# A change to a kernel

A Trainium2 kernel in raw Bass. Each change is traced through the code before it is run; then its result is given, and at the end why.

## The inputs

From the reference program:

~~~python
D_MODEL = 1024
BATCH = 1
SEQ = 512
DEPTH = 1
MEM_LEN = 256
ATTN_HEADS = 16
ATTN_KV_HEADS = 4
HEAD_DIM = 64
WINDOW = 128
BLOCK = 128
SSD_EXPAND = 2
D_INNER = SSD_EXPAND * D_MODEL
SSD_HEAD_DIM = 64
SSD_HEADS = D_INNER // SSD_HEAD_DIM
SSD_GROUPS = 8
D_STATE = 128
CONV_K = 5
CHUNK = 128
X_HEADS = 4
X_HEAD_DIM = 128
D_FF = 4 * D_MODEL
EPS = 1e-6
Q_W = ATTN_HEADS * HEAD_DIM
KV_W = ATTN_KV_HEADS * HEAD_DIM
BC_W = SSD_GROUPS * D_STATE
XBC_W = D_INNER + 2 * BC_W
DT_W = 2 * SSD_HEADS
GATE_W = 2 * D_MODEL
OFF_K = Q_W
OFF_V = OFF_K + KV_W
OFF_Z = OFF_V + KV_W
OFF_XBC = OFF_Z + D_INNER
OFF_DT = OFF_XBC + XBC_W
OFF_GATE = OFF_DT + DT_W
D_IN_PROJ = OFF_GATE + GATE_W
CHUNK_2 = 64
ROPE_THETA = 10000.0
A_HEADS = 8
A_DK = 64
A_DV = 64
CONV_K_2 = 4
B_HEADS = 8
B_KV_HEADS = 2
B_HD = 64
IDX_HEADS = 8
IDX_HD = 64
TOPK_MAX = 256
N_GROUPS = 4
EXPERTS_PER_GROUP = 4
N_EXPERTS = N_GROUPS * EXPERTS_PER_GROUP
TOPK_IN_GROUP = 2
D_EXPERT = 256
A_QK_W = A_HEADS * A_DK
def setup_inputs(seed=0):
    out = dict(first_inputs(seed))
    for name, value in second_inputs(seed + 1).items():
        if name != "x":
            out[name + "_2"] = value
    return out
def setup_inputs(seed=0):
    import zlib
    import numpy as np
    out = dict(_drawn_inputs(seed))
    spreads = {}
    factors = {'attn_sink': 7.432,
     'conv_b': 2.708,
     'd_skip': 3.666,
     'norm_cross': 5.583,
     'norm_mem': 5.48,
     'b_gate_2': 5.098,
     'a_norm_g_2': 3.445,
     'b_router_group_2': 27.217,
     'b_router_expert_2': 12.046,
     'final_norm_g_2': 8.0,
     'norm_ffn': 3.907,
     'norm2_g_2': 3.138}
    for name, (base, spread) in spreads.items():
        noise = np.random.default_rng([zlib.crc32(name.encode()), seed]).standard_normal(out[name].shape)
        drawn = base * np.exp(spread * noise) if base else spread * noise
        out[name] = jnp.asarray(drawn.astype(out[name].dtype))
    for name, factor in factors.items():
        out[name] = (out[name] * factor).astype(out[name].dtype)
    return out
~~~

## The kernel

This version passes the check below. Parts that the changes do not touch are left out, as marked.

~~~python
from contextlib import ExitStack
import numpy as np
import concourse.bass as bass
from concourse import mybir
ALU = mybir.AluOpType
ACT = mybir.ActivationFunctionType
F32 = mybir.dt.float32
I32 = mybir.dt.int32
F32R = mybir.dt.float32r
AX = mybir.AxisListType
P = 128
T = 512
NT = T // P
D = 1024
# ... lines 15 to 18 left out
NEG = -1e30
MEM = 256
HEADS, KV_HEADS, HD = 16, 4, 64
D_INNER, SSD_HEADS, GROUPS, D_STATE, TAPS = 2048, 32, 8, 128, 5
GH = SSD_HEADS // GROUPS
# ... lines 24 to 29 stand in the diff
OFF_XBC = OFF_Z + D_INNER
OFF_DT = OFF_XBC + D_INNER + 2 * GROUPS * D_STATE
# ... lines 32 to 46 left out
class Pair:
    def __init__(self, tensor):
        self.hi, self.lo = tensor[:, 0], tensor[:, 1]
    def shaped(self, chunks, n):
        part = Pair.__new__(Pair)
        part.hi, part.lo = (t.rearrange("p a b -> p (a b)")[:, 0:chunks * n].rearrange("p (a b) -> p a b", a=chunks)
                            for t in (self.hi, self.lo))
        return part
class Core:
    def __init__(self, nc, ctx):
        self.nc, self.ctx = nc, ctx
        self.ps = ctx.enter_context(nc.psum_tensor("ps", [P, 8, BANK], F32))
# ... lines 59 to 61 left out
        self.arena = ctx.enter_context(nc.sbuf_tensor("arena", [P, self.arena_size], F32))
        self.arena_at = nc.sbuf_base - 4 * self.arena_size
        self.top = 0
        self.pairs = 0
        self.weights_at = self.arena_size - 4 * Project.SLOT
# ... lines 67 to 80 left out
    def semaphore(self, name):
        return self.ctx.enter_context(self.nc.semaphore(name))
    def take_pair(self, chunks, n):
        size = 2 * chunks * n
        self.top = -(-self.top // 8) * 8
        assert self.top + size <= self.arena_size, (self.top, size)
        t = self.nc.alloc_sbuf_tensor_at(f"pair_{self.pairs}", [P, 2, chunks, n], F32R,
                                         offset=self.arena_at + 4 * self.top)
        self.pairs += 1
        self.top += size
        return Pair(t)
    def pair_at(self, at, chunks, n):
        top, self.top = self.top, at
        pair = self.take_pair(chunks, n)
        self.top = top
# ... lines 96 to 99 left out
        for at in (hi_at, lo_at):
# ... lines 101 to 104 left out
        pair.hi, pair.lo = parts
# ... lines 106 to 110 left out
        pair.hi, pair.lo = rows[:, :, hi:hi + n], rows[:, :, lo:lo + n]
        return pair
    def take(self, *shape):
        n = int(np.prod(shape))
        assert self.top + n <= self.arena_size, (self.top, n)
        v = self.arena[:, self.top:self.top + n]
        self.top += n
        if len(shape) == 2:
            v = v.rearrange("p (a b) -> p a b", a=shape[0])
        elif len(shape) == 3:
            v = v.rearrange("p (a b c) -> p a b c", a=shape[0], b=shape[1])
        elif len(shape) == 4:
            v = v.rearrange("p (a b c d) -> p a b c d", a=shape[0], b=shape[1], c=shape[2])
        return v
# ... lines 125 to 130 left out
    def begin(self, eng, stage):
        if stage:
            for other in self.fence.values():
                eng.wait_ge(other, stage)
# ... lines 135 to 139 left out
    def __init__(self, kind, weights, act, kc, cols, slots, store, on="act", nt=T, needs=False, source=None,
                 follow=None, with_last=False, fresh=None, then=None, early=False):
        self.kind, self.weights, self.act, self.kc, self.cols = kind, weights, act, kc, cols
# ... lines 143 to 150 left out
        self.sem, self.base = sem, base
    def at(self, n):
        return self.sem, self.base + n
class Beside:
    def __init__(self, steps, costs=None, at=None, **engines):
        self.steps, self.engines, self.at = steps, engines, at
        self.done = dict.fromkeys(engines, 0)
        costs = costs or [1] * steps
        assert len(costs) == steps
        self.cost = sum(costs)
        self.begins = [sum(costs[:n]) for n in range(steps)]
    def due(self, part, total):
        if self.at:
            return sum(part >= at for at in self.at)
        return sum(begin * total < part * self.cost for begin in self.begins)
    def upto(self, name, eng, n):
        while name in self.engines and self.done[name] < min(n, self.steps):
            self.engines[name](eng, self.done[name])
            self.done[name] += 1
# ... lines 170 to 172 left out
    def __init__(self, core, jobs, repeat=1, start=None, params=None, lead=None, beside=None, between_loads=None,
                 banks=4, rests="dve"):
        self.BANKS, self.rests = banks, rests
        self.core, self.repeat, self.pair, self.start = core, repeat, core.weights, start
        self.next, self.ahead, self.source_ahead = None, 0, False
        assert core.top <= core.weights_at, core.top
        self.lead, self.beside, self.between_loads = lead or {}, beside, between_loads
# ... lines 180 to 234 left out
        core = self.core
# ... lines 236 to 268 left out
        core, n = self.core, self.width(k)
# ... lines 270 to 273 left out
        core, n = self.core, self.width(k)
# ... lines 275 to 313 left out
        core, nc = self.core, self.core.nc
        step = self.plan[k]
# ... lines 316 to 353 left out
        core, step = self.core, self.plan[k]
# ... lines 355 to 397 left out
        for k, step in enumerate(self.plan):
# ... lines 399 to 411 left out
        for k, step in enumerate(self.plan):
# ... lines 413 to 431 left out
def columns_of(w, kc, width, base=0, row0=0):
# ... lines 433 to 436 left out
        self.core, self.src, self.gain, self.root, self.whole, self.pair = core, src, gain, root, whole, pair
# ... lines 438 to 440 left out
    def begin(self):
        self.chunk0 = self.core.chunks
        self.core.chunks += DC
# ... lines 444 to 459 left out
        self.core, self.src, self.sq, self.scale, self.diag, self.small = core, src, sq, scale, diag, small
# ... lines 461 to 469 left out
        core = self.core
# ... lines 471 to 484 left out
        core = self.core
# ... lines 486 to 498 left out
        self.core, self.src, self.sq, self.moving, self.scale, self.diag = core, src, sq, moving, scale, diag
# ... lines 500 to 510 left out
        core = self.core
# ... lines 512 to 525 left out
        core = self.core
        squares, summed, var_ready, root_ready = core.norm_sems
        v, r, a = self.small
        sums = core.ps[:, 4, 0:2 * NT].rearrange("p (t n) -> p t n", n=2)
# ... lines 530 to 558 left out
def mixer_kernel(nc, IN, out, debug):
    with ExitStack() as ctx:
        core = Core(nc, ctx)
        ps = core.ps
        sem = core.semaphore
        core.norm_sems = [core.semaphore(n) for n in ("squares_ready", "squares_summed", "variance_ready", "root_ready")]
# ... lines 565 to 570 stand in the diff
        LE, GT, LT, GE = (core.take(P) for _ in range(4))
# ... lines 572 to 575 left out
        pieces, at = [], 0
# ... lines 577 to 593 left out
        core.top = -(-core.top // 8) * 8
# ... lines 595 to 604 left out
        def stage_load():
# ... lines 606 to 614 left out
            def pool(gp):
# ... lines 616 to 622 left out
                for m, cmp, mult in ((LE, ALU.is_ge, -1), (GT, ALU.is_gt, 1), (LT, ALU.is_gt, -1), (GE, ALU.is_ge, 1)):
                    gp.affine_select(out=m, in_=m, compare_op=cmp, fill=0.0, base=0,
                                     pattern=[[-mult, P]], channel_multiplier=mult)
# ... lines 626 to 636 left out
            def tensor(pe):
# ... lines 638 to 645 left out
                for t in range(PROWS):
                    mm = nc.tensor.transpose(ps[:, 0, t * P:(t + 1) * P], rows[:, t, :], core.ident)
# ... lines 648 to 653 stand in the diff
# ... lines 654 to 659 left out
            def vector(dve):
                for c in range(chunks):
                    dve.wait_ge(s_turned_to, base + c + 1)
# ... lines 663 to 684 left out
        def copy_store(dst, scale=1.0, per_slot=2):
# ... lines 686 to 718 left out
        def stage_attention():
# ... lines 720 to 725 left out
            W = 3 * P
# ... lines 727 to 731 left out
            S, PR, PT = 6, 3, 3
            s, pr, pt = core.take(S, W + 1), core.take(PR, W + 1), core.take(PT, W)
            U = HEADS * NT
            top, shift, total, den = (core.take(U) for _ in range(4))
            staged = core.take(2, T)
# ... lines 737 to 743 stand in the diff
                for half in range(2):
                    for copy in range(2):
                        ins = eng.tensor_tensor(keys[64 * copy:64 * copy + 64, 2 * u + half, copy, :],
# ... lines 747 to 880 left out
            def scalar(act, u):
# ... lines 882 to 899 left out
                if c is not None:
                    act.wait_ge(s_turned_to, attn_base + c + 1)
                    act.activation(qT[:, c, :], ps[:, 6, :], ACT.Copy).then_inc(attn_copied, 1)
            def park_store(eng, i, u, acc, r):
                m = 2 * i + u
                if m >= 2:
# ... lines 906 to 912 stand in the diff
                        sp.dma_start(gate_parked[:, m, :], staged[:, m % 2, :]).then_inc(s_gate_parked[m % 2], 16)
            core.top = beside_at
            gates = project([
# ... lines 916 to 921 stand in the diff
        def softplus(x, u, a, b, ready, base, act_too):
            r0, r1 = ready
            def vector(dve):
# ... lines 925 to 927 left out
                dve.wait_ge(r1, base + 1)
# ... lines 929 to 947 left out
            def scalar(act):
                act.wait_ge(r0, base + 1)
                act.activation(u, u, ACT.Exp).then_inc(r1, 1)
            return vector, scalar
        expert_signals, router_signals = [], []
        def stages_ssd(attnT, gate_a):
# ... lines 954 to 957 left out
            H = SSD_HEADS
            dt = core.take(2, NT, H)
            a = core.take(2, NT, H)
            into = core.take(2, NT, H)
            wst = core.take(2, NT, H)
# ... lines 963 to 977 stand in the diff
            hP = hP1
            core.top = merged_at
            wP = core.take_pair(2, DC * P)
            core.top = here
            def params(sp):
                core.begin(sp, before)
                sp.dma_start(bias.rearrange("p d h -> p (d h)"), broadcast(IN["dt_bias"], 2 * H)).then_inc(s_par, 16)
                sp.dma_start(alog.rearrange("p d h -> p (d h)"), broadcast(IN["a_log"], 2 * H)).then_inc(s_par, 16)
                sp.dma_start(dskip, broadcast(IN["d_skip"], H)).then_inc(s_par, 16)
            soft_v, soft_a = softplus(raw, u_, a_, b_, softplus_sems, 0, None)
            def decay_vector(dve, step):
# ... lines 989 to 994 left out
                if step == 1:
# ... lines 996 to 998 left out
                    dve.wait_ge(s_a, 1)
                    for d in range(2):
                        for c in range(NT):
# ... lines 1002 to 1030 stand in the diff
                    n = NT * H
                    for bank, masks in ((4, (LE, GE)), (5, (core.ones, core.ones)), (6, (GT, LT))):
# ... lines 1033 to 1038 stand in the diff
                    act.activation(gate_a[:, m, :], gate_a[:, m, :], ACT.Sigmoid).then_inc(gate_made, 1)
            def branch_store(eng, i, u, acc, r):
                m = 2 * i + u
                eng.wait_ge(gate_made, m + 1)
# ... lines 1043 to 1053 stand in the diff
            cv = core.take(4, T)
# ... lines 1055 to 1067 stand in the diff
            core.top = mark
            zt, y = (core.ring[:, 1, DC * GW + i * NT * GW:DC * GW + (i + 1) * NT * GW]
                     .rearrange("p (c n) -> p c n", c=NT) for i in range(2))
# ... lines 1071 to 1077 stand in the diff
                 "logits_shifted", "exponentials", "choices_made", "choice_sums_made", "slots_made",
# ... lines 1079 to 1082 left out
            (w_landed0, w_landed1, u_ready, u_copied, z_ready, z_stored, conv_ready, feat_ready, turned,
             tok_ready, xw_ready, st_ready, prev_ready, cb_ready, cb_read, am_ready, diff_ready, ex_ready, m_ready,
             y_ready, y_read, y_done, ss_ready, v_ready, root_ready, y_final, y_turned, y_stored, diag_done, pads_zeroed) = (
# ... lines 1086 to 1100 stand in the diff
            slot0 = core.ring[:, 0, :].rearrange("p (k n) -> p k n", k=DC)
            slot1 = core.ring[:, 1, 0:DC * GW].rearrange("p (k n) -> p k n", k=DC)
# ... lines 1103 to 1107 left out
            SUMS = (4, 6)
            def chunk_of(g, j):
                return (2 * g, 2 * g + 1, g + 2 * GROUPS, g + 3 * GROUPS)[j]
            def after(eng, s, value):
                if not isinstance(value, int) or value > 0:
                    eng.wait_ge(s, value)
            def columns(at, n):
                return slice(at, at + n) if isinstance(at, int) else bass.ds(at, n)
# ... lines 1116 to 1130 left out
            def ssd_sync(sp):
                def load_xbc(g):
                    after(sp, u_ready, g * 4)
                    for c, n, at in ((GW, D_STATE, OFF_B + g * D_STATE), (0, GW, OFF_XBC + g * GW),
                                     (GW + D_STATE, D_STATE, OFF_C + g * D_STATE)):
                        sp.dma_start(slot0[:, :, c:c + n], wv[:, :, columns(at, n)]).then_inc(w_landed0, 16)
# ... lines 1137 to 1151 stand in the diff
                    pe.wait_ge(w_split, g * 5 + (n + 1))
                    if n == 0:
                        after(pe, cb_read, g)
# ... lines 1155 to 1157 left out
                    for k in range(DC):
                        mm = product(nc, ps[:, bank, :], [t[:, k, :] for t in wt], [hP.hi[:, k, :], hP.lo[:, k, :]],
# ... lines 1160 to 1175 stand in the diff
                        for t in range(NT):
                            mm = nc.tensor.transpose(ps[:, 6 + j, t * P:(t + 1) * P], y[:, t, j * P:(j + 1) * P],
                                                     core.ident)
# ... lines 1179 to 1187 left out
                def front(g, turn_last):
# ... lines 1189 to 1199 left out
                    for c in range(NT):
                        t = slice(c * P, (c + 1) * P)
                        mm = nc.tensor.matmul(ps[:, 3, t], fT[:, 2, t], fT[:, 3, t], start=True, stop=True)
                    mm.then_inc(cb_ready, 1)
# ... lines 1204 to 1216 stand in the diff
                    sums(g, 1)
                def back(g, between):
                    for c in range(NT):
                        between(c)
                        if c + 1 < NT:
                            sums(g, 2 * c + 2)
                            sums(g, 2 * c + 3)
# ... lines 1224 to 1242 stand in the diff
                        features(0, n)
# ... lines 1244 to 1251 left out
            def ssd_scalar(act):
                def weights_hi(g, n):
                    src, hi, _ = weights_of(n)
# ... lines 1255 to 1261 left out
                    act.activation(hi, src, ACT.Copy).then_inc(w_hi, 1)
# ... lines 1263 to 1265 left out
                def copy_up(g, n):
                    act.wait_ge(u_ready, g * 4 + (n + 1))
                    after(act, conv_ready, g * 4)
                    act.activation(up[:, ORDER[n], PAD:PAD + T], ps[:, BANKS_X[n], :], ACT.Copy).then_inc(u_copied, 1)
# ... lines 1270 to 1279 left out
                def to_tokens(g):
                    for j in range(3):
                        act.wait_ge(turned, g * 3 + (j + 1))
                        src = ps[:, j, :].rearrange("p (t n) -> p t n", t=NT)
                        dst = xt[:, :, j * P:(j + 1) * P] if j < 2 else Bt
                        act.activation(dst, src, ACT.Copy).then_inc(tok_ready, 1)
                def silu_z(g):
                    for t in range(NT):
                        act.wait_ge(z_ready, g * 4 + (t // 2 * 2 + 2))
                        act.activation(zt[:, t, :], ps[:, 4 + t // 2, t % 2 * GW:(t % 2 + 1) * GW],
# ... lines 1290 to 1297 stand in the diff
                        act.wait_ge(ss_ready, g * 4 + (c - 1))
# ... lines 1299 to 1312 left out
                def store_y(g):
                    for j in range(2):
                        act.wait_ge(y_turned, g * 2 + (j + 1))
                        act.activation(chunk(ssdT, 2 * g + j).rearrange("p a t -> p (a t)"), ps[:, 6 + j, :], ACT.Copy,
                                       scale=chunk(col["ssd_norm"], 2 * g + j)).then_inc(y_stored, 1)
# ... lines 1318 to 1350 left out
            def per_head(t, g, d, c=None):
                if c is None:
                    return t[:, d, :, columns(g * GH, GH)].unsqueeze(3).to_broadcast([P, NT, GH, 64])
                return t[:, d, c, columns(g * GH, GH)].unsqueeze(2).to_broadcast([P, GH, 64])
            heads = lambda t: t.rearrange("p (r n) -> p r n", r=GH)
            def ssd_vector(dve):
                def weights_lo(g, n):
                    src, hi, lo = weights_of(n)
                    dve.wait_ge(w_hi, g * 5 + (n + 1))
                    dve.tensor_tensor(lo, src, hi.bitcast(F32), ALU.subtract).then_inc(w_split, 1)
# ... lines 1361 to 1363 left out
                def conv(g, n):
# ... lines 1365 to 1368 left out
                    for k in range(1, TAPS):
                        dve.drain()
                        ins = dve.scalar_tensor_tensor(out=cv[:, j, :], in0=up[:, j, k:k + T],
                                                       scalar=chunk(cw[:, k, :], m), in1=cv[:, j, :],
                                                       op0=ALU.mult, op1=ALU.add)
# ... lines 1374 to 1383 stand in the diff
                    adds = {}
                    for n in range(6):
                        adds[n // 3, n % 3] = ps[:, n // 2, (n % 2) * GW:(n % 2 + 1) * GW]
                    for d in range(2):
                        dve.tensor_copy(prev[:, d, (1, 2)[d], :], adds[d, 0])
                    for i in (1, 2):
                        steps = [(d, (i, 3 - i)[d], (i + 1, 2 - i)[d]) for d in range(2)]
                        dve.drain()
                        for d, c, to in steps:
                            dve.tensor_tensor(heads(prev[:, d, to, :]), heads(prev[:, d, c, :]),
                                              per_head(whole, g, d, c), ALU.mult)
                        dve.drain()
# ... lines 1396 to 1416 stand in the diff
                        dve.wait_ge(diag_done, g + 1)
# ... lines 1418 to 1423 left out
                        dve.tensor_tensor(y[:, c, :], ps[:, 7, 0:GW], xd[:, c, :], ALU.add).then_inc(y_read, 1)
# ... lines 1425 to 1431 left out
                        dve.tensor_tensor(y[:, c, :], y[:, c, :], zt[:, c, :], ALU.mult).then_inc(y_done, 1)
                        if c + 1 < NT:
                            between(c)
                def norm(g):
                    dve.wait_ge(ss_ready, g * 4 + 4)
                    dve.tensor_scalar(vv, ss, 1.0 / GW, EPS, ALU.mult, ALU.add).then_inc(v_ready, 1)
# ... lines 1438 to 1461 left out
                def last(g):
                    back(g, lambda n: None)
# ... lines 1464 to 1502 stand in the diff
            ssd = dict(sp=ssd_sync, pe=ssd_tensor, act=ssd_scalar, dve=ssd_vector, pool=ssd_pool)
# ... lines 1504 to 1512 left out
            def ring_free(sp, k):
                if k == 0:
                    sp.wait_ge(u_ready, 4 * GROUPS)
                if k == 2:
                    sp.wait_ge(z_ready, NT * GROUPS)
                if k == 3:
                    sp.wait_ge(y_turned, 2 * GROUPS)
# ... lines 1520 to 1542 left out
            def mem_tensor(pe, step):
# ... lines 1544 to 1736 left out
        def stages_second():
# ... lines 1738 to 1763 left out
            CV = 8
# ... lines 1765 to 1846 left out
            PLACES = (10, 26, 34, 40, 44) + tuple(range(48, 48 + 8 * (DC + 1), 8))
# ... lines 1848 to 1869 left out
            CONV = 27
# ... lines 1871 to 2037 left out
            FS = (10, 6, 7, 8, 9, 0, 1, 2, 3, 4, 5)
# ... lines 2039 to 2161 left out
            def index_tensor(pe, step):
# ... lines 2163 to 2374 left out
            S = core.take(4, P)
# ... lines 2376 to 2831 left out
        def stages_moe():
# ... lines 2833 to 2881 left out
            JOIN_BANKS = ((0, 1), (2, 3), (5, 6), (4, 7))
# ... lines 2883 to 3416 left out
        core.top = mark2
# ... lines 3418 to 3420 left out
        core.top = mark2 = core.top - DC * T
# ... lines 3422 to 3427 left out
        core.top = mark2
# ... lines 3429 to 3487 left out
~~~

## The check

Each version is built for the chip and then run in the instruction-level simulator with its race detector on. The run must end, and the outputs must be finite and agree with the reference within bounds. A version can fail by a data race, a semaphore race, a deadlock, NaN or inf, wrong values, a read of memory that it has not written, or a refusal by the build. The simulator fills memory that was never written with NaN and refuses most reads of bytes that still belong to an earlier tile.

## Change 1, to the kernel above

~~~diff
--- before.py
+++ after.py
@@ -24,6 +24,8 @@
 GW = D_INNER // GROUPS
 X_HEADS, XD = 4, 128
 D_FF = 4096
+RANK = 4 * GH
+ROW = 2 * GH * P + 2 * P
 OFF_K = HEADS * HD
 OFF_V = OFF_K + KV_HEADS * HD
 OFF_Z = OFF_V + KV_HEADS * HD
@@ -565,6 +567,7 @@
         core.scaled, core.scaled_count = core.semaphore("norm_scaled"), 0
         TILES = EXPERTS + 2 * T // P - 1
         normed_rows = nc.dram_tensor("normed_rows", (T, D), F32, kind="Internal").ap()
+        decay_rows = nc.dram_tensor("decay_rows", (GROUPS * NT * RANK, ROW), F32, kind="Internal").ap()
         expert_results = nc.dram_tensor("expert_results", ((TILES - 1) * P, D), F32, kind="Internal").ap()
         core.ident = core.take(P)
         core.ones = core.take(P)
@@ -648,6 +651,7 @@
                 mm.then_inc(s_turned, 1)
             return dict(sp=sync, pool=pool, dve=vector, act=scalar, pe=tensor)
         s_turned_to = sem("activations_turned")
+        s_rows, s_frame = sem("sink_landed_then_decay_rows_stored"), sem("distances_then_decay_row_frame_made")
         turns = [0]
         def turn(src, dst, chunks, nt=T):
             base = turns[0]
@@ -737,7 +741,7 @@
             beside_at = core.top
             core.top = above
             w = IN["w_in"][0]
-            s_sink, s_dist, attn_copied = sem("sink_landed"), sem("distances_made"), sem("mixed_rows_turned_copied")
+            s_sink, s_dist, attn_copied = s_rows, s_frame, sem("mixed_rows_turned_copied")
             def k_store(eng, i, u, acc, r):
                 if u == 0:
                     eng.wait_ge(s_dist, 1)
@@ -906,7 +910,27 @@
                     eng.wait_ge(s_gate_parked[m % 2], 16 * (m // 2))
                 return eng.activation(staged[:, m % 2, :], acc, ACT.Copy)
             act0 = core.stored["act"]
+            frame = core.arena[0:RANK, core.weights_at - ROW:core.weights_at]
+            def frame_pool(gp):
+                rates, ones_at = frame[:, 0:2 * GH * P], frame[:, 2 * GH * P:ROW]
+                gp.memset(rates, 0.0)
+                gp.memset(ones_at, 1.0)
+                gp.drain()
+                blocks = rates.rearrange("p (d r l) -> p d r l", d=2, r=GH)
+                for part in (2, 3):
+                    gp.affine_select(out=blocks, in_=blocks, compare_op=ALU.not_equal, fill=1.0, base=-part * GH,
+                                     pattern=[[0, 2], [-1, GH], [0, P]], channel_multiplier=1)
+                    gp.drain()
+                gp.affine_select(out=ones_at, in_=ones_at, compare_op=ALU.is_ge, fill=0.0, base=2 * GH - 1,
+                                 pattern=[[0, 2 * P]], channel_multiplier=-1)
+                gp.drain().then_inc(s_frame, 1)
             def store_gates(sp, k):
+                if k == 6:
+                    sp.wait_ge(s_frame, 2)
+                    for n in range(4):
+                        whole = decay_rows.rearrange("(n k) x -> k n x", k=RANK)
+                        sp.dma_start(whole[:, n * GROUPS:(n + 1) * GROUPS, :],
+                                     frame.unsqueeze(1).to_broadcast([RANK, GROUPS, ROW])).then_inc(s_rows, 16)
                 for m in ((2 * k - 12, 2 * k - 11) if k < 8 else range(4, 8)):
                     if m >= 0:
                         sp.wait_ge(core.unit_stored["act"], act0 + m + 1)
@@ -916,6 +940,7 @@
                 Job("features", columns_of(w, DC, 256, OFF_GATE + D), hP1, DC, 256, 4, park_store),
                 Job("features", columns_of(w, DC, 256, OFF_GATE), hP1, DC, 256, 4, copy_store(gate))],
                 beside=Beside(U + 7, pe=tensor, dve=vector, act=scalar), between_loads=store_gates, banks=3)
+            gates["pool"] = frame_pool
             core.top = above_q
             return first, gates, qT, gate
         softplus_sems = sem("softplus_arg"), sem("softplus_exp")
@@ -963,15 +988,22 @@
             whole = core.take(2, NT, H)
             bias, alog = core.take(2, H), core.take(2, H)
             dskip = core.take(H)
-            a_parts, strict = core.take_pair(1, 2 * NT * H), core.take_pair(1, P)
+            one_diag, shut = core.take_pair(1, P), core.take_pair(1, P)
             after_dt = core.top
             raw = dt_raw
             u_, a_, b_ = (core.take(NT * 2 * H) for _ in range(3))
+            log_dt = core.take(NT, 2 * H)
+            row_parts = [core.take(T) for _ in range(4)]
+            rounded = [nc.alloc_sbuf_tensor_at(f"decay_row_part_{n}", [P, T], F32R,
+                                               offset=core.arena_at + 4 * (core.top - (4 - n) * T)) for n in range(4)]
+            after_rows = core.top
             core.top = after_dt
             raw4 = raw.rearrange("p (c d h) -> p c d h", c=NT, d=2)
             s_par, s_a, s_exp, s_a_ready, s_sums = (
-                sem(n) for n in ("ssd_parameters_landed", "a_log_exp", "decay_exp",
-                                 "log_decays_ready", "decay_sums_ready"))
+                sem(n) for n in ("ssd_parameters_landed", "a_log_exp_then_row_parts_of_act", "decay_exp_then_odd_rows_landed",
+                                 "log_decays_ready_then_row_parts_of_dve", "decay_sums_ready"))
+            row_hi, row_lo, turn_hi, turn_lo = range(4)
+            forward, backward = slice(0, H), slice(H, 2 * H)
             before = len(stages)
             parked = nc.dram_tensor("parked", (P, DC, T), F32, kind="Internal").ap()
             here = core.top
@@ -1002,29 +1034,50 @@
                             ins = dve.scalar_tensor_tensor(out=a[:, d, c, :], in0=dt[:, d, c, :], scalar=-1.0,
                                                            in1=alog[:, d, :], op0=ALU.mult, op1=ALU.mult)
                     ins.then_inc(s_a_ready, 1)
-                if step == 2:
-                    dve.wait_ge(s_a, 2)
-                    dve.tensor_tensor(a_parts.lo[:, 0, :], a.rearrange("p d c h -> p (d c h)"), a_parts.hi[:, 0, :].bitcast(F32),
-                                      ALU.subtract)
+                    dve.tensor_scalar(log_dt.rearrange("p c h -> p (c h)"), raw, 1e-30, None, ALU.max).then_inc(s_a_ready, 1)
                 if step == 3:
                     dve.wait_ge(s_exp, 1)
                     dve.tensor_tensor(wst, wst, dt, ALU.mult)
+                if step == 5:
+                    sums = ps[:, 7, :]
+                    dve.wait_ge(s_a, 3)
+                    dve.tensor_tensor(rounded[row_lo][forward, :], sums[forward, :],
+                                      rounded[row_hi][forward, :].bitcast(F32), ALU.subtract)
+                    dve.scalar_tensor_tensor(out=rounded[row_lo][backward, :], in0=sums[backward, :], scalar=-1.0,
+                                             in1=rounded[row_hi][backward, :].bitcast(F32), op0=ALU.mult, op1=ALU.subtract)
+                    dve.wait_ge(s_a, 4)
+                    dve.scalar_tensor_tensor(out=row_parts[turn_lo][forward, :], in0=sums[forward, :], scalar=-1.0,
+                                             in1=row_parts[turn_lo][forward, :], op0=ALU.mult, op1=ALU.add)
+                    dve.tensor_tensor(row_parts[turn_lo][backward, :], sums[backward, :], row_parts[turn_lo][backward, :],
+                                      ALU.add).then_inc(s_a_ready, 1)
+                    dve.wait_ge(s_a, 5)
+                    dve.tensor_tensor(rounded[turn_lo][0:2 * H, :], row_parts[turn_lo][0:2 * H, :],
+                                      rounded[turn_hi][0:2 * H, :].bitcast(F32), ALU.subtract).then_inc(s_a_ready, 1)
             def decay_scalar(act, step):
                 if step == 0:
                     act.wait_ge(s_par, 48)
                     act.activation(alog, alog, ACT.Exp).then_inc(s_a, 1)
                     soft_a(act)
                 if step == 2:
-                    act.activation(strict.hi[:, 0, :], GT, ACT.Copy)
-                    act.activation(strict.lo[:, 0, :], LT, ACT.Copy)
-                    act.wait_ge(s_a_ready, 1)
-                    act.activation(a_parts.hi[:, 0, :], a.rearrange("p d c h -> p (d c h)"), ACT.Copy).then_inc(s_a, 1)
+                    act.activation(one_diag.hi[:, 0, :], core.ident, ACT.Copy)
+                    act.activation(shut.hi[:, 0, :], GT, ACT.Copy, scale=NEG)
+                    act.activation(shut.lo[:, 0, :], LT, ACT.Copy, scale=NEG)
+                    act.wait_ge(s_a_ready, 2)
+                    act.activation(log_dt.rearrange("p c h -> p (c h)"), log_dt.rearrange("p c h -> p (c h)"), ACT.Ln)\
+                        .then_inc(s_a, 1)
                 if step == 3:
                     act.wait_ge(s_sums, 1)
                     flat = lambda t: t.rearrange("p d c h -> p (d c h)")
                     act.activation(flat(into), ps[:, 4, 0:2 * NT * H], ACT.Exp)
                     act.activation(flat(whole), ps[:, 5, 0:2 * NT * H], ACT.Exp)
                     act.activation(flat(wst), ps[:, 6, 0:2 * NT * H], ACT.Exp).then_inc(s_exp, 1)
+                if step == 5:
+                    act.wait_ge(s_sums, 2)
+                    act.activation(rounded[row_hi][forward, :], ps[forward, 7, :], ACT.Copy)
+                    act.activation(rounded[row_hi][backward, :], ps[backward, 7, :], ACT.Copy, scale=-1.0).then_inc(s_a, 1)
+                    act.activation(row_parts[turn_lo][0:2 * H, :], ps[0:2 * H, 4, :], ACT.Copy).then_inc(s_a, 1)
+                    act.wait_ge(s_a_ready, 3)
+                    act.activation(rounded[turn_hi][0:2 * H, :], row_parts[turn_lo][0:2 * H, :], ACT.Copy).then_inc(s_a, 1)
             def decay_tensor(pe, step):
                 if step == 2:
                     pe.wait_ge(s_a_ready, 1)
@@ -1033,6 +1086,15 @@
                         for d in range(2):
                             mm = nc.tensor.matmul(ps[:, bank, d * n:(d + 1) * n], masks[d],
                                                   a[:, d].rearrange("p c h -> p (c h)"), start=True, stop=True)
+                    mm.then_inc(s_sums, 1)
+                if step == 4:
+                    pe.wait_ge(s_exp, 1)
+                    pe.wait_ge(s_a, 2)
+                    for d, (where, mask) in enumerate(((forward, LE), (backward, LT))):
+                        for c in range(NT):
+                            nc.tensor.matmul(ps[where, 7, c * P:(c + 1) * P], a[:, d, c, :], mask, start=True, stop=True)
+                    for c in range(NT):
+                        mm = nc.tensor.transpose(ps[0:2 * H, 4, c * P:(c + 1) * P], log_dt[:, c, :], core.ident)
                     mm.then_inc(s_sums, 1)
             def gates_scalar(act):
                 for m in range(DC):
@@ -1043,11 +1105,11 @@
                 return eng.tensor_tensor(merged[:, m, :], acc, gate_a[:, m, :], ALU.mult)
             gate_made = sem("gates_made")
             dve0 = core.stored["dve"]
-            core.top = after_dt + 3 * NT * 2 * H
+            core.top = after_rows
             branch = project([Job("features", columns_of(IN["w_attn_branch"][0], DC, 256), None, DC, 256, 4, branch_store,
                                   on="dve", source=attnT)],
                              params=params, lead=dict(act=gates_scalar),
-                             beside=Beside(4, pe=decay_tensor, act=decay_scalar, dve=decay_vector))
+                             beside=Beside(6, pe=decay_tensor, act=decay_scalar, dve=decay_vector))
             core.top = after_dt
             PAD = TAPS // 2
             up = core.take(4, T + 2 * PAD)
@@ -1055,13 +1117,15 @@
             fT = core.take(4, T)
             xt = core.take(NT, GW)
             Bt = core.take(NT, D_STATE)
-            xw = core.take(4, NT, GW)
+            xw = core.take(2, NT, GW)
             xd = core.take(NT, GW)
             prev = core.take(2, NT, GW)
-            cb = core.take(2, NT, P)
-            am = [core.take_pair(1, GH * P) for _ in range(2)]
-            ex = core.take(2, GH * P)
-            M = xw[:, 2:4].rearrange("p a c n -> p (a c n)").rearrange("p (a n) -> p a n", a=4)
+            cb = core.take(NT, P)
+            ex = core.take(2, 2, GH * P)
+            M = core.take(2, GH * P)
+            core.top = -(-core.top // 8) * 8
+            row_in = core.take(2, ROW)
+            row = nc.alloc_sbuf_tensor_at("decay_row_slots", [P, 2, ROW], F32R, offset=core.arena_at + 4 * (core.top - 2 * ROW))
             off = core.take(2, GW)
             junk = core.take(2, GW)
             ss, vv, rr, aa = (core.take(NT) for _ in range(4))
@@ -1071,7 +1135,7 @@
             later = dict(zip(
                 ("xbc_ready", "xbc_copied", "z_ready", "z_stored", "conv_ready", "features_ready", "turned",
                  "tokens_ready", "weighted_ready", "chunk_states_ready", "states_ready", "cb_ready", "cb_read",
-                 "steps_ready", "sums_ready", "decays_ready", "mixers_ready", "y_ready", "y_read", "y_gated",
+                 "even_rows_landed", "sums_ready", "decays_ready", "mixers_ready", "y_ready", "y_read", "y_gated",
                  "squares_ready", "variance_ready", "root_ready", "y_normed", "y_turned", "y_stored",
                  "diagonal_made", "weights_hi_made", "weights_split", "pads_zeroed"),
                 ("logits_made", "tokens_turned", "rows_normed", "stream_copied", "constants_made",
@@ -1086,15 +1150,16 @@
                 sem(f"ssd_{n}" + (f"_then_expert_{later[n]}" if n in later else "")) for n in (
                     "xbc_weights_landed", "z_weights_landed", "xbc_ready", "xbc_copied", "z_ready",
                     "z_stored", "conv_ready", "features_ready", "turned", "tokens_ready", "weighted_ready",
-                    "chunk_states_ready", "states_ready", "cb_ready", "cb_read", "steps_ready", "sums_ready",
+                    "chunk_states_ready", "states_ready", "cb_ready", "cb_read", "even_rows_landed", "sums_ready",
                     "decays_ready", "mixers_ready", "y_ready", "y_read", "y_gated", "squares_ready", "variance_ready",
                     "root_ready", "y_normed", "y_turned", "y_stored", "diagonal_made", "pads_zeroed"))
+            row_landed = [am_ready, s_exp]
             split_before = core.slots
             w_hi, w_split = (sem(f"ssd_{n}_then_expert_{later[n]}") for n in ("weights_hi_made", "weights_split"))
             expert_signals.extend(Signal(s, GROUPS * n) for s, n in (
                 (u_ready, 4), (u_copied, 4), (z_ready, 4), (z_stored, 4), (conv_ready, 4), (feat_ready, 4), (turned, 3),
-                (tok_ready, 3), (xw_ready, 4), (st_ready, 1), (prev_ready, 1), (cb_ready, 1), (cb_read, 1),
-                (am_ready, 8), (diff_ready, 8), (ex_ready, 8), (m_ready, 8), (y_ready, 4), (y_read, 4), (y_done, 4),
+                (tok_ready, 3), (xw_ready, 2), (st_ready, 1), (prev_ready, 1), (cb_ready, 1), (cb_read, 1),
+                (am_ready, 32), (diff_ready, 8), (ex_ready, 8), (m_ready, 4), (y_ready, 4), (y_read, 4), (y_done, 4),
                 (ss_ready, 4), (v_ready, 1), (root_ready, 1), (y_final, 1), (y_turned, 2), (y_stored, 2),
                 (diag_done, 1), (w_hi, 5), (w_split, 5)))
             wv = w.rearrange("(k p) n -> p k n", p=P)
@@ -1137,15 +1202,49 @@
                 def load_z(g):
                     after(sp, z_ready, g * 4)
                     sp.dma_start(slot1, wv[:, :, columns(OFF_Z + g * GW, GW)]).then_inc(w_landed1, 16)
+                def load_rows(g, c):
+                    if c >= 2:
+                        sp.wait_ge(diff_ready, g * 8 + (2 * c - 2))
+                    else:
+                        after(sp, diff_ready, g * 8 + (2 * c - 2))
+                    src = decay_rows[columns((g * NT + c) * RANK, RANK), :]
+                    sp.dma_start(row_in[0:RANK, c % 2, :], src).then_inc(row_landed[c % 2], 16)
+                def store_rows():
+                    sp.wait_ge(s_a, 5)
+                    sp.wait_ge(s_a_ready, 4)
+                    sp.wait_ge(s_rows, 16 + 64)
+                    group, chunk_of_rows = NT * RANK * ROW, RANK * ROW
+                    for d in range(2):
+                        for c in range(NT):
+                            t = slice(c * P, (c + 1) * P)
+                            heads_at = slice(d * H, (d + 1) * H)
+                            for n in range(2):
+                                at = c * chunk_of_rows + n * GH * ROW + d * GH * P
+                                sp.dma_start(bass.AP(decay_rows.tensor, at, [[group, GROUPS], [ROW + P, GH], [1, P]]),
+                                             row_parts[(row_hi, row_lo)[n]][heads_at, t]).then_inc(s_rows, 16)
+                                at = c * chunk_of_rows + (2 + n) * GH * ROW + 2 * GH * P + d * P
+                                sp.dma_start(bass.AP(decay_rows.tensor, at, [[group, GROUPS], [ROW, GH], [1, P]]),
+                                             row_parts[(turn_hi, turn_lo)[n]][heads_at, t]).then_inc(s_rows, 16)
+                    sp.wait_ge(s_rows, 16 + 64 + 32 * 16)
                 sp.wait_ge(core.split, split_before)
                 load_xbc(0)
                 load_z(0)
                 for m in range(DC):
                     sp.wait_ge(core.unit_stored["dve"], dve0 + m + 1)
                     sp.dma_start(parked[:, m, :], merged[:, m, :]).then_inc(s_unparked, 16)
+                store_rows()
+                core.begin(sp, before + 1)
+                load_rows(0, 0)
+                load_rows(0, 1)
                 with sp.Fori(0, GROUPS - 1) as g:
                     load_xbc(g + 1)
                     load_z(g + 1)
+                    load_rows(g, 2)
+                    load_rows(g, 3)
+                    load_rows(g + 1, 0)
+                    load_rows(g + 1, 1)
+                load_rows(GROUPS - 1, 2)
+                load_rows(GROUPS - 1, 3)
             def ssd_tensor(pe):
                 def features(g, n):
                     bank = BANKS_X[n]
@@ -1160,16 +1259,19 @@
                                      start=k == 0, stop=k == DC - 1)
                     mm.then_inc(u_ready, 1)
                 def sums(g, n):
-                    pe.wait_ge(am_ready, g * 8 + (n + 1))
+                    c, d = n // 2, n % 2
                     if n == 0:
                         pe.wait_ge(z_stored, g * 4 + 4)
                     if n == 1:
                         after(pe, y_stored, g * 2)
                     after(pe, ex_ready, g * 8 + (n - 1))
-                    mask = (strict.hi, strict.lo)[n % 2][:, 0, :]
-                    nc.tensor.matmul(ps[:, SUMS[n % 2], :], mask, am[n % 2].lo[:, 0, :], start=True, stop=False)
-                    nc.tensor.matmul(ps[:, SUMS[n % 2], :], mask, am[n % 2].hi[:, 0, :], start=False, stop=True)\
-                        .then_inc(diff_ready, 1)
+                    nc.tensor.matmul(ps[:, SUMS[d], :].rearrange("p (r l) -> p r l", r=GH), one_diag.hi[:, 0, :],
+                                     (shut.hi, shut.lo)[d].to_broadcast([P, GH, P]), start=True, stop=False)
+                    if d == 0:
+                        pe.wait_ge(row_landed[c % 2], g * 32 + (16 * (c // 2) + 16 + c % 2))
+                    slot = row[0:RANK, c % 2, :]
+                    nc.tensor.matmul(ps[:, SUMS[d], :], slot[:, 2 * GH * P + d * P:2 * GH * P + (d + 1) * P],
+                                     slot[:, d * GH * P:(d + 1) * GH * P], start=False, stop=True).then_inc(diff_ready, 1)
                 def turn_y(g):
                     pe.wait_ge(y_final, g + 1)
                     for j in range(2):
@@ -1204,13 +1306,13 @@
                     after(pe, y_read, g * 4)
                     z_product(g, (2, 3))
                     turn_last()
-                    pe.wait_ge(xw_ready, g * 4 + 2)
+                    pe.wait_ge(xw_ready, g * 2 + 2)
                     pe.wait_ge(tok_ready, g * 3 + 3)
                     n = 0
                     for d, chunks in ((0, (0, 1, 2)), (1, (3, 2, 1))):
                         for c in chunks:
                             mm = nc.tensor.matmul(ps[:, n // 2, (n % 2) * GW:(n % 2 + 1) * GW], Bt[:, c, :],
-                                                  xw[:, 2 + d, c, :], start=True, stop=True)
+                                                  xw[:, d, c, :], start=True, stop=True)
                             n += 1
                     mm.then_inc(st_ready, 1)
                     sums(g, 0)
@@ -1224,19 +1326,16 @@
                         t = slice(c * P, (c + 1) * P)
                         if c == 0:
                             pe.wait_ge(prev_ready, g + 1)
-                            pe.wait_ge(xw_ready, g * 4 + 4)
                         else:
                             pe.wait_ge(y_read, g * 4 + c)
                         if c > 0:
                             nc.tensor.matmul(ps[:, 5, 0:GW], fT[:, 3, t], prev[:, 0, c, :], start=True, stop=True)
                         if c < NT - 1:
                             nc.tensor.matmul(ps[:, 5, GW:2 * GW], fT[:, 3, t], prev[:, 1, c, :], start=True, stop=True)
-                        pe.wait_ge(m_ready, g * 8 + (2 * c + 2))
+                        pe.wait_ge(m_ready, g * 4 + (c + 1))
                         for r in range(GH):
-                            for d in range(2):
-                                mm = nc.tensor.matmul(ps[:, 7, r * 64:(r + 1) * 64],
-                                                      M[:, (2 * c + d) % 4, r * P:(r + 1) * P],
-                                                      xw[:, d, c, r * 64:(r + 1) * 64], start=d == 0, stop=d == 1)
+                            mm = nc.tensor.matmul(ps[:, 7, r * 64:(r + 1) * 64], M[:, c % 2, r * P:(r + 1) * P],
+                                                  xt[:, c, r * 64:(r + 1) * 64], start=True, stop=True)
                         mm.then_inc(y_ready, 1)
                 def first():
                     for n in range(4):
@@ -1290,8 +1389,9 @@
                                        ACT.Silu).then_inc(z_stored, 1)
                 def decay(g, n):
                     act.wait_ge(diff_ready, g * 8 + (n + 1))
-                    after(act, m_ready, g * 8 + (n - 1))
-                    act.activation(ex[:, n % 2, :], ps[:, SUMS[n % 2], :], ACT.Exp).then_inc(ex_ready, 1)
+                    if n >= 4:
+                        act.wait_ge(m_ready, g * 4 + (n // 2 - 1))
+                    act.activation(ex[:, n // 2 % 2, n % 2, :], ps[:, SUMS[n % 2], :], ACT.Exp).then_inc(ex_ready, 1)
                 def square(g, c):
                     act.wait_ge(y_done, g * 4 + (c + 1))
                     if c >= 2:
@@ -1374,10 +1474,7 @@
                     ins.then_inc(conv_ready, 1)
                 def masks(g):
                     dve.wait_ge(cb_ready, g + 1)
-                    for d, mask in enumerate((LE, GE)):
-                        ins = dve.tensor_tensor(cb[:, d], ps[:, 3, :].rearrange("p (c n) -> p c n", c=NT),
-                                                mask.unsqueeze(1).to_broadcast([P, NT, P]), ALU.mult)
-                    ins.then_inc(cb_read, 1)
+                    dve.tensor_copy(cb, ps[:, 3, :].rearrange("p (c n) -> p c n", c=NT)).then_inc(cb_read, 1)
                     dve.drain()
                 def states(g):
                     dve.wait_ge(st_ready, g + 1)
@@ -1396,21 +1493,20 @@
                         for d, c, to in steps:
                             dve.tensor_tensor(prev[:, d, to, :], adds[d, i], prev[:, d, to, :], ALU.add)
                     dve.drain().then_inc(prev_ready, 1)
-                def mixers(g, n):
-                    c, d = n // 2, n % 2
-                    dve.wait_ge(ex_ready, g * 8 + (n + 1))
-                    if n >= 4:
-                        dve.wait_ge(y_ready, g * 4 + (n // 2 - 1))
-                    dve.tensor_tensor(heads(M[:, n % 4, :]), heads(ex[:, n % 2, :]),
-                                      cb[:, d, c, :].unsqueeze(1).to_broadcast([P, GH, P]), ALU.mult)\
+                def mixer(g, c):
+                    dve.wait_ge(ex_ready, g * 8 + (2 * c + 2))
+                    dve.tensor_tensor(ex[:, c % 2, 0, :], ex[:, c % 2, 0, :], ex[:, c % 2, 1, :], ALU.add)
+                    dve.drain()
+                    if c >= 2:
+                        dve.wait_ge(y_ready, g * 4 + (c - 1))
+                    dve.tensor_tensor(heads(M[:, c % 2, :]), heads(ex[:, c % 2, 0, :]),
+                                      cb[:, c, :].unsqueeze(1).to_broadcast([P, GH, P]), ALU.mult)\
                         .then_inc(m_ready, 1)
                 def back(g, between):
-                    mixers(g, 0)
-                    mixers(g, 1)
+                    mixer(g, 0)
                     for c in range(NT):
                         if c + 1 < NT:
-                            mixers(g, 2 * c + 2)
-                            mixers(g, 2 * c + 3)
+                            mixer(g, c + 1)
                         else:
                             between(c)
                         dve.wait_ge(y_ready, g * 4 + (c + 1))
@@ -1464,39 +1560,21 @@
                     norm(g)
                 looped(dve, first, middle, last)
             def ssd_pool(gp):
-                def steps(g, n):
-                    c, d = n // 2, n % 2
-                    if n >= 2:
-                        gp.wait_ge(diff_ready, g * 8 + (n - 1))
-                    for part, out in ((a_parts.lo, am[n % 2].lo), (a_parts.hi, am[n % 2].hi)):
-                        table = part[:, 0, :].bitcast(F32).rearrange("p (d c h) -> p d c h", d=2, c=NT)
-                        ins = gp.tensor_tensor(out.rearrange("p a (r l) -> p (a r) l", r=GH),
-                                               (LE, GE)[d].unsqueeze(1).to_broadcast([P, GH, P]),
-                                               table[:, d, c, columns(g * GH, GH)].unsqueeze(2).to_broadcast([P, GH, P]),
-                                               ALU.mult)
-                    ins.then_inc(am_ready, 1)
                 def weighted(g, n, t):
                     for c in range(NT):
-                        ins = gp.tensor_tensor(heads(xw[:, n, c, :]), heads(xt[:, c, :]), per_head(t, g, n % 2, c), ALU.mult)
+                        ins = gp.tensor_tensor(heads(xw[:, n, c, :]), heads(xt[:, c, :]), per_head(t, g, n, c), ALU.mult)
                     ins.then_inc(xw_ready, 1)
                 def group(g):
                     gp.wait_ge(tok_ready, g * 3 + 2)
-                    weighted(g, 2, wst)
-                    weighted(g, 3, wst)
-                    for n in range(2):
-                        steps(g, n)
-                    weighted(g, 0, dt)
-                    weighted(g, 1, dt)
-                    for n in range(2, 4):
-                        steps(g, n)
+                    weighted(g, 0, wst)
+                    weighted(g, 1, wst)
                     after(gp, y_read, g * 4)
                     for c in range(NT):
                         ins = gp.tensor_tensor(heads(xd[:, c, :]), heads(xt[:, c, :]),
                                                dskip[:, columns(g * GH, GH)].unsqueeze(2).to_broadcast([P, GH, 64]),
                                                ALU.mult)
                     ins.then_inc(diag_done, 1)
-                    for n in range(4, 8):
-                        steps(g, n)
+                gp.wait_ge(s_rows, 16 + 64 + 32 * 16)
                 group(0)
                 with gp.Fori(0, GROUPS - 1) as g:
                     group(g + 1)
~~~

### Trace

1. Hunks in order.
- Constants: RANK=16, ROW=2·4·128+256=1280. DRAM `decay_rows` is added.
- `s_rows`/`s_frame` replace the sink and distance semaphores.
- Pool builds `frame`. SP stores it four times at k==6.
- `one_diag`/`shut` replace `a_parts`/`strict`. `log_dt` and `row_parts` (with F32R alias `rounded`) follow `b_`.
- Decay steps 4 and 5 use banks 7 and 4. `Beside` goes from 4 to 6.
- `xw` is halved, `cb`, `ex` and `M` are reshaped, and `row_in` is added.
- SP gains `load_rows`/`store_rows`. `am_ready` and `s_exp` count row landings.
- PE `sums` takes new operands in its two matmuls and y reads `xt`. ACT writes four `ex` places, DVE has `mixer`, and Pool drops `steps`.

2. Frame contents. For `part` 2 the select fills 1.0 where p-8-r=0, and for part 3 where p-12-r=0. Rates rows 8..15 are therefore block identities. `ones_at` keeps 1.0 while 7-p>=0, so for rows 0..7. Drains separate dependent Pool writes. `s_frame` reaches 2 after the drain, and SP waits for 2. The counts agree. The placement against the gates stage's other tensors is not printed.

3. Row addresses. Row values go to row n·4+r, column d·512+r·128, through step ROW+P. Turned values go to row 8+n·4+r, column 1024+d·128. The source holds 32 heads as 8 groups of 4, so 4096 elements stand on each side. Stores number 2·4·2·2=32, and the final value 16+64+512 matches. The waits for the frame stores come first, so the overwrite of the DRAM frame is ordered. How the builder treats [8,4,128] against [32,128] is not printed.

4. Does the algebra hold? Forward: cum[l] sits in the rows and log dt[s]-cum[s] in the turned part. Backward: `LT` gives an exclusive prefix, negated for l and positive for s. The old product had k>=l and k<s, the same interval. `GT` shuts s>l forward and `LT` shuts s<l backward, and the diagonal stays open in both. exp(-1e30) is 0 and the log is clamped at 1e-30, so no infinity appears.

5. Decay counts. `s_a_ready`: a is 1, max is 2, turned sum is 3, last lo is 4. `s_a`: alog 1, log 2, row_hi 3, copy of bank 4 is 4, turn_hi 5. ACT's step 5 waits 3, which DVE raises after `s_a` 4, so there is no cycle. PE's step 4 waits `s_exp` 1 before it overwrites bank 4, after ACT's reads of 4, 5 and 6. On bank 7, ACT finishes before DVE starts through `dve.wait_ge(s_a, 3)`. Next, ACT reads bank 4 while DVE reads bank 7. The Trainium skill puts a collision at one bank and quadrant, so those two are safe.

6. Row slots. Even landings for g=0: c=0 waits 16, c=2 waits 32. Odd ones start from `s_exp`=1: 17 and 33. For g=3, c=2 the wait is 96+32=128, four groups of two landings. Refill of slot 0 for (g,2) waits `diff_ready` 8g+2, after both sums of chunk 0. (g+1,0) waits 8g+6 and (g+1,1) waits 8g+8. Each matches the last reader. Two loads of one semaphore are never in flight, since the next waits for sums that waited for the previous landing. The last group ends at 256 for even slots.

7. Deadlock around the SP queue? `load_z(g+1)` waits z_ready 4g+4, which PE gives in front(g) before `sums(g, 0)`. `load_rows(g, 2)` then needs only sums 0 and 1. Sums 4 and 5 follow on PE. The order makes progress.

8. `ex` and `M`. n=4 waits m_ready 4g+1, mixer 0's. For n<4 of the next group there is no wait. Does an older mixer still read it? PE waited m_ready 4g+4 in back(g) before it issued sums(g+1,0), whose `diff_ready` ACT waits for, so that is ordered. `M` slot 0 at c=2 waits y_ready 4g+1. At the next group DVE has already waited 4g+4.

9. PE now reads `xt` in the y product. ACT rewrites `xt` after `turned` of the next group, whose transposes PE issues after back(g), and matmuls finish in program order. `wait_ge(tok_ready, g * 3 + 3)` covers the first read. The removed `xw_ready` 4 guarded only data no longer used.

10. Space in the ssd block: am -2048, xw -2048, cb -512, ex +1024, M +1024, rows +2560 words, a net of 0 before rounding. `a_parts` to `one_diag` saves 256 words.

11. Lifetime of `row_parts`. From `after_dt`: u_, a_, b_ take 3·256=768, log_dt 256, so the parts lie at words 1024..3071. After `core.top = after_dt`, `up` takes 4·516=2064 words at 0..2063 and `cv` takes 2064..4111. So ACT's `up[:, ORDER[n], ...]` writes and DVE's `cv` writes hit bytes that 32 DMAs in `store_rows` read. Partitions 0..63 are shared.

12. What orders them? `store_rows` stands in `ssd_sync`, after SP has left the branch stage, so a fence for that earlier stage cannot cover these transfers. `core.begin(sp, before + 1)` holds SP only. The sole other wait for 592 is Pool's `gp.wait_ge(s_rows, 16 + 64 + 32 * 16)`, yet Pool's first write, `xw`, begins at word 2064+2048+2048+1024+512=7696, outside the parts.

13. Does ACT get it indirectly? `copy_up(0, 0)` waits u_ready 1 and `after(conv_ready, 0)` adds nothing. u_ready comes from PE's features, which wait w_split 1, from DVE, from w_hi, from ACT. The weights were loaded by `load_xbc(0)`, before `store_rows`. A hidden wait for `s_unparked` would say nothing of the row stores, since SP issues them after the parked copies. Pool's signals `xw_ready` and `diag_done` come later than `up` and `cv`. An unchanged line cannot wait for an `s_rows` value that did not exist before, and no added ACT or DVE line does. The write after the DMA read is unordered.

14. The sink wait shares `s_rows` with the frame stores. Its wait is in left-out lines, so nothing is concluded.

15. Weighing. Counts, masks and slot reuse agree. The fault left is ACT's copy into `up` (and DVE's into `cv`) against in-flight stores from `row_parts`, unordered on every schedule. The forecast is a data race in SBUF. The doubt lies in the left-out starts of the ACT and DVE stages.

Verdict before the run: it fails with a data race (chance of passing: 32 in 100).

### Result

The version read memory that it had not written, or went out of bounds.

~~~text
RuntimeError: Attempt to read data for sbuf tensor arena (id: 8) accessed memory that's potentially conflicting with
  - decay_row_part_0_55 (line 997, 
~~~

## Trying a fix

The refused read goes through `arena`, while its bytes belong to `decay_row_part_0_55`, allocated at line 997; the message is cut there. ACT writes part 0 through `rounded[row_hi]`, an F32R tensor laid over `row_parts[row_hi]`. `store_rows` then sources its first DMA from `row_parts`, an arena view. That added source line is the fault, and the turned parts repeat it. The repair here reads through the tensor that wrote, with `bitcast(F32)` to keep the copy free of a cast. The row slots have the same slip reversed: DMA writes `row_in`, PE reads `row`. Steps 11 to 13 also stand on the printed lines: ACT and DVE may write `up` and `cv` over parts still being stored, so the patch gives both the wait for all 592 of `s_rows` at their entry.

~~~diff
--- before.py
+++ after.py
@@ -1209,5 +1209,5 @@
                         after(sp, diff_ready, g * 8 + (2 * c - 2))
                     src = decay_rows[columns((g * NT + c) * RANK, RANK), :]
-                    sp.dma_start(row_in[0:RANK, c % 2, :], src).then_inc(row_landed[c % 2], 16)
+                    sp.dma_start(row[0:RANK, c % 2, :].bitcast(F32), src).then_inc(row_landed[c % 2], 16)
                 def store_rows():
                     sp.wait_ge(s_a, 5)
@@ -1222,8 +1222,8 @@
                                 at = c * chunk_of_rows + n * GH * ROW + d * GH * P
                                 sp.dma_start(bass.AP(decay_rows.tensor, at, [[group, GROUPS], [ROW + P, GH], [1, P]]),
-                                             row_parts[(row_hi, row_lo)[n]][heads_at, t]).then_inc(s_rows, 16)
+                                             rounded[(row_hi, row_lo)[n]][heads_at, t].bitcast(F32)).then_inc(s_rows, 16)
                                 at = c * chunk_of_rows + (2 + n) * GH * ROW + 2 * GH * P + d * P
                                 sp.dma_start(bass.AP(decay_rows.tensor, at, [[group, GROUPS], [ROW, GH], [1, P]]),
-                                             row_parts[(turn_hi, turn_lo)[n]][heads_at, t]).then_inc(s_rows, 16)
+                                             rounded[(turn_hi, turn_lo)[n]][heads_at, t].bitcast(F32)).then_inc(s_rows, 16)
                     sp.wait_ge(s_rows, 16 + 64 + 32 * 16)
                 sp.wait_ge(core.split, split_before)
@@ -1350,4 +1350,5 @@
                 looped(pe, first, middle, last)
             def ssd_scalar(act):
+                act.wait_ge(s_rows, 16 + 64 + 32 * 16)
                 def weights_hi(g, n):
                     src, hi, _ = weights_of(n)
@@ -1455,4 +1456,5 @@
             heads = lambda t: t.rearrange("p (r n) -> p r n", r=GH)
             def ssd_vector(dve):
+                dve.wait_ge(s_rows, 16 + 64 + 32 * 16)
                 def weights_lo(g, n):
                     src, hi, lo = weights_of(n)
~~~

All four parts are now stored through the tensors that wrote them last, and the row slots are written and read through one tensor, so no alias read remains there. The new waits need only SP's stores, which depend on branch-stage signals, so no cycle is seen. Counts and space are unchanged. What remains is the left-out code: the sink wait that shares `s_rows`, the frame's place, and the build's view of DMA-written F32R operands. A pass is somewhat likelier than not. Chance of passing: 64 in 100.

The patched version passed the check.

The message and the pass together bear out that the mixed names were the reported fault, although the same patch also added the two waits. Renaming only quiets the check; the program moves the same bytes. The two new waits order the `up` and `cv` overlap, but no run tested them alone or reported that race; the patched version was not run on a chip. At the entries they also hold back ACT's `weights_hi` and DVE's `weights_lo`. What counts is that the waits stand before the first `up` and `cv` writes.

## Why change 1 failed

The check refuses most reads of bytes that still belong to another tensor; that rule comes from the check's description. Before the change the split decays were a pair, `a_parts`: they were written through its parts and read through the same parts with `bitcast(F32)`, so one tensor owned them throughout.

Taken alone, the renaming changes neither address nor 4-byte width, and the Trainium skill's DMA page says that a float32r source is read as float32. This naming fault is therefore the checker's only. Not run on a chip.

The trace in hindsight. No step asked under which name the parts are written and read. Step 1 noted "`row_parts` (with F32R alias `rounded`)", and step 5 traced only the counts and the PSUM banks of those ACT and DVE lines. Two names for one address were assumed equal. Step 6 passed over the same slip in the row slots.

The overlap of steps 11 to 13 recounts correctly: parts at words 1024 to 3071, `up` at 0 to 2063, `cv` from 2064. No printed line of the failing version orders it, but the starts of the ACT and DVE stages are left out and no run reported it, so it is not shown to be a race. Step 15 is false where it calls this overlap the fault left: the store read fails without it, and the run ended in that refusal and not in the data race of the verdict. The patched version keeps the overlap in space and orders it in time: ACT and DVE wait for 592 before they touch `up` and `cv`.

To carry over. When a change lays a second tensor over arena words, follow each word from its last writer to every reader, DMAs included, and check that both use the same tensor, with `bitcast` for the other dtype. Do this apart from the ordering check.
